# A change to a kernel

A Trainium2 kernel in Tile. Each change is traced through the code before it is run; then its result is given, and at the end why.

## The inputs

From the reference program:

~~~python
D_MODEL = 1024
BATCH = 1
SEQ = 2048
DEPTH = 1
PLE_DIM = 256
ATT_HEADS = 8
ATT_KV_HEADS = 2
HEAD_DIM = 64
WINDOW = 128
BLOCK = 128
D_ATT = ATT_HEADS * HEAD_DIM
D_KV = ATT_KV_HEADS * HEAD_DIM
D_RNN = D_MODEL - D_ATT
RNN_BLOCKS = 8
RNN_BLOCK_DIM = D_RNN // RNN_BLOCKS
RNN_CONV = 4
LRU_C = 8.0
D_MIX = D_ATT + D_RNN
D_IN = D_ATT + 2 * D_KV + 2 * D_RNN
D_FF = 3 * D_MODEL
FFN_CONV = 3
LN_EPS = 1e-5
ALPHA = float((2 * DEPTH) ** 0.25)
BETA = float((8 * DEPTH) ** -0.25)
kernel_name = "hymba_swa_sink_rglru_convglu_deepnorm"
_first_inputs = setup_inputs
_narrow_inputs = setup_inputs
~~~

The reference program's inputs, by name, type and shape:

~~~text
x: float32 [1, 2048, 1024]
p: float32 [1, 1, 2048, 256]
w_in: float32 [1, 1024, 1792]
attn_sinks: float32 [1, 8]
rnn_conv_w: float32 [1, 4, 512]
rnn_conv_b: float32 [1, 512]
gate_a_w: float32 [1, 8, 64, 64]
gate_a_b: float32 [1, 512]
gate_x_w: float32 [1, 8, 64, 64]
gate_x_b: float32 [1, 512]
lru_lambda: float32 [1, 512]
w_out: float32 [1, 1024, 1024]
ln1_g: float32 [1, 1024]
ln1_b: float32 [1, 1024]
w_ffn_up: float32 [1, 1024, 6144]
ffn_conv_w: float32 [1, 3, 3072]
ffn_conv_b: float32 [1, 3072]
w_ffn_down: float32 [1, 3072, 1024]
ple_gate_w: float32 [1, 1024, 1024]
ple_gate_b: float32 [1, 1024]
ple_proj: float32 [1, 256, 1024]
ln2_g: float32 [1, 1024]
ln2_b: float32 [1, 1024]
~~~

## The kernel

This version passes the check below. Lines that stand in the diff are not repeated here, as marked.

~~~python
from contextlib import ExitStack
import concourse.bass as bass
import concourse.tile as tile
from concourse import mybir
from concourse.masks import make_identity
from concourse._compat import with_exitstack
F32 = mybir.dt.float32
F32R = mybir.dt.float32r
U32 = mybir.dt.uint32
AF = mybir.ActivationFunctionType
ALU = mybir.AluOpType
AX = mybir.AxisListType
P = 128
T = 512
NCH = 4
DM = 1024
NF = 24
# ... lines 18 to 26 stand in the diff
def f(ap):
    return ap.bitcast(F32)
@with_exitstack
def kernel_body(
    ctx: ExitStack,
    tc: tile.TileContext,
    xt: bass.AP,
    xn: bass.AP,
    pt: bass.AP,
    w: bass.AP,
    gw: bass.AP,
    par: bass.AP,
    rows: bass.AP,
    sinks: bass.AP,
    out: bass.AP,
):
    nc = tc.nc
# ... lines 44 to 64 stand in the diff
        return t.rearrange("p (h s) -> p h s", h=4)
    def split_ps(src, hi, lo, scale=None):
        if scale is None:
            ACT.copy(hi, src)
            DVE.tensor_tensor(lo, src, f(hi), ALU.subtract)
        else:
            ACT.activation(hi, src, AF.Copy, scale=scale)
            DVE.scalar_tensor_tensor(lo, src, scale, f(hi), ALU.mult, ALU.subtract)
    def order(i, earlier):
        for e in earlier:
            tc.add_manual_dep(
                i.ins, e.ins.name,
                mybir.DependencyInfo(mybir.DependencyClass.NoSync, mybir.DependencyReason.DATA),
                reason="issue order")
        return i
    fences = [[], []]
    def fence():
        if fences[1]:
            fences[:] = [fences[1], []]
    def act(*a, **k):
        i = order(ACT.activation(*a, **k), fences[0])
        fences[1].append(i)
# ... lines 87 to 125 stand in the diff
        lam = sm("s4", 4)
        DVE.tensor_scalar(lam, pc(C_LAM, 4), -1.0, None, ALU.mult)
        ab = sm("s4", 4)
        DVE.tensor_tensor(ab, lam, pc(C_LAM, 4), ALU.max)
        ey = sm("s4", 4)
        act(ey, ab, AF.Exp, scale=-1.0)
        fence()
        y2 = cst.tile([P, 4], F32, tag="y2", name="y2")
        DVE.tensor_scalar(y2, ey, 2.0, None, ALU.add)
        zr = cst.tile([P, 4], F32, tag="zr", name="zr")
        DVE.reciprocal(zr, y2)
        DVE.tensor_tensor(zr, zr, ey, ALU.mult)
        z2 = cst.tile([P, 4], F32, tag="z2", name="z2")
        DVE.tensor_tensor(z2, zr, zr, ALU.mult)
        ser = cst.tile([P, 4], F32, tag="ser", name="ser")
        DVE.tensor_scalar(ser, z2, 1.0 / 19.0, 1.0 / 17.0, ALU.mult, ALU.add)
        for k in (15, 13, 11, 9, 7, 5, 3, 1):
            DVE.tensor_tensor(ser, ser, z2, ALU.mult)
            DVE.tensor_scalar(ser, ser, 1.0 / k, None, ALU.add)
        DVE.tensor_tensor(ser, ser, zr, ALU.mult)
        relu = sm("s4", 4)
        DVE.tensor_scalar(relu, lam, 0.0, None, ALU.max)
        sp = cst.tile([P, 4], F32, tag="sp", name="sp")
# ... lines 149 to 166 stand in the diff
        DVE.bn_aggr(mv, st)
        rs = sm("rs", 2)
        act(rs[:, 0:1], mv[:, 1:2], AF.Sqrt, bias=epst)
# ... lines 170 to 223 stand in the diff
                s = slice((2 * j + kind) * P, (2 * j + kind + 1) * P)
                mm3(pg, gwh[:, s], gwl[:, s], xch, xcl, True, True, after)
                act(dst, pg, AF.Sigmoid, bias=pc(bc + j))
            DVE.tensor_tensor(xcs[j], xcs[j], gi, ALU.mult)
            act(rt[:, 1, :], rt[:, 0, :], AF.Tanh, scale=p4sp[:, j:j + 1])
            rts.append(rt)
        for j in range(4):
            px = bank("acc")
            done = first_stage(px, W_IN + 6 + j, xh, xl)
            if c == 0 and j == 0:
                SP.dma_start(prm, par)
# ... lines 235 to 245 stand in the diff
            xch = tm("pch", F32R)
            xcl = tm("pcl", F32R)
            ACT.copy(xch, xc)
            DVE.tensor_tensor(xcl, xc, f(xch), ALU.subtract)
            xcs.append(xc)
            xsp.append((xch, xcl))
            if c == 0 and j == 0:
                gst = wst_p.tile([P, 1024], F32, tag="wst", name=nm("wst"))
                SP.dma_start(gst, gw)
            if c == 0 and j == 1:
                split_sb(gst, gwh, gwl)
            if j > 1:
                gates(j - 2, done[2:3])
        if c > 0:
            for t in (*kk, *kl):
                DVE.tensor_copy(t[:, 0:P], f(t[:, T:T + P]))
            for t in vs:
                DVE.tensor_copy(t[:, 0, :], f(t[:, 4, :]))
        pk = bank("a")
        done = first_stage(pk, W_IN + 0, xh, xl)
        for g in range(2):
            gp, op = HALF[g], HALF[1 - g]
            split_ps(pk[gp], kk[g][gp, P:], kl[g][gp, P:])
            DVE.tensor_copy(kk[g][op, P:], f(kk[g][gp, P:]))
            DVE.tensor_copy(kl[g][op, P:], f(kl[g][gp, P:]))
        gates(2, done[2:3])
        pv = bank("a")
        done = first_stage(pv, W_IN + 1, xh, xl)
        gates(3, done[2:3])
        fence()
        for j in range(4):
            act(rts[j][:, 1, :], rts[j][:, 1, :], AF.Sqrt)
        fence()
        for j in range(4):
            act(rts[j][:, 0, :], rts[j][:, 0, :], AF.Exp, scale=m8sp[:, j:j + 1])
        for j in range(4):
            a, s, xc = rts[j][:, 0, :], rts[j][:, 1, :], xcs[j]
            DVE.scalar_tensor_tensor(s, a, 1.0, s, ALU.add, ALU.mult)
            DVE.tensor_tensor(s, s, xc, ALU.mult)
            DVE.tensor_tensor_scan(xc, a, s, htail[:, j:j + 1], ALU.mult, ALU.add)
# ... lines 286 to 292 stand in the diff
            for g in range(2):
                gp, op = HALF[g], HALF[1 - g]
                split_ps(pq[gp], qs_[g][gp, j, :], qs_[g][op, j, :], scale=0.125)
            if j == 0:
                vtp = bank("b")
                for n in range(4):
                    order(PE.transpose(vtp[:, n * P:(n + 1) * P], vt[:, n * P:(n + 1) * P], ident), done[-1:])
                vb = tm("P")
                ACT.copy(vb, vtp)
                for g in range(2):
                    split_sb(v4(vb)[:, :, 64 * g:64 * g + 64], vs[g][:, 1:5, 0:64], vs[g][:, 1:5, 64:128])
        def scores(n, g):
            first_block = c == 0 and n == 0
            qs = slice(n * P, (n + 1) * P)
            k0 = P if first_block else 0
            mx = sm("mx", 4)
            scs = []
            for hb in range(2):
                sc = bank(("sc", "acc")[g])
                scv = sc.rearrange("p (h s) -> p h s", h=2)
                group = []
                for hh in range(2):
                    j = 2 * hb + hh
                    ks = slice(n * P + k0, n * P + 256)
                    o = scv[:, hh, k0:]
                    order(PE.matmul(o, qs_[g][:, j, qs], kk[g][:, ks], start=True, stop=False), group)
                    group = [PE.matmul(o, qs_[g][:, j, qs], kl[g][:, ks], start=False, stop=True)]
                prev = neg.unsqueeze(1).broadcast_to([P, 2, P]) if first_block else scv[:, :, 0:P]
                DVE.copy_predicated(scv[:, :, P:], upper.bitcast(U32).unsqueeze(1).broadcast_to([P, 2, P]), prev)
                DVE.tensor_reduce(mx[:, 2 * hb:2 * hb + 2], scv[:, :, P:], AX.X, ALU.max)
                scs.append(scv)
            return scs, mx, group
        def softmax(g, scs, mx):
            snkg = snk[:, 4 * g:4 * g + 4]
            nmx = sm("nmx", 4)
            DVE.scalar_tensor_tensor(nmx, mx, -1.0, nsnk[:, 4 * g:4 * g + 4], ALU.mult, ALU.min)
            es = sm("es", 4)
            DVE.tensor_tensor(es, snkg, nmx, ALU.add)
            act(es, es, AF.Exp)
            sums = sm("sums", 4)
            pe = tm("P")
            pev = v4(pe)
            for j in range(4):
                act(pev[:, j, :], scs[j // 2][:, j % 2, P:], AF.Exp,
                    bias=nmx[:, j:j + 1], accum_out=sums[:, j:j + 1])
            DVE.tensor_tensor(sums, sums, es, ALU.add)
            rin = sm("rin", 4)
            DVE.reciprocal(rin, sums)
            DVE.tensor_tensor(pev, pev, rin.unsqueeze(2).broadcast_to([P, 4, P]), ALU.mult)
            ptp = bank("b")
            for j in range(4):
                PE.transpose(ptp[:, j * P:(j + 1) * P], pe[:, j * P:(j + 1) * P], ident)
            ph = tm("ph", F32R)
            pl = tm("pl", F32R)
            split_ps(ptp, ph, pl)
            return ph, pl
        def weigh(n, g, ph, pl, after):
            first_block = c == 0 and n == 0
            qs = slice(n * P, (n + 1) * P)
            gp = HALF[g]
            pch = tm("pch", F32R)
            pcl = tm("pcl", F32R)
            for src, dst in ((ph, pch), (pl, pcl)):
                POOL.affine_select(out=v4(dst), in_=v4(f(src)), compare_op=ALU.is_ge, fill=0.0,
                                   base=0, pattern=[[0, 4], [1, P]], channel_multiplier=-1)
            po = bank("b")
            vc, vp = vs[g][:, n + 1, :], vs[g][:, n, :]
            order(PE.matmul(po, vc, pch, start=True, stop=False), after)
            PE.matmul(po, vc, pcl, start=False, stop=first_block)
            if not first_block:
                for t in (ph, pl):
                    POOL.affine_select(out=v4(t), in_=v4(f(t)), compare_op=ALU.is_gt, fill=0.0,
# ... lines 365 to 371 stand in the diff
            ACT.copy(ah, v4(at)[gp])
            DVE.tensor_tensor(al, v4(at)[gp], f(ah), ALU.subtract)
        items = [(n, g) for n in range(4) for g in range(2)]
        live, last_scores = {}, []
        for i in range(len(items) + LAG):
            sc_ = scores(*items[i]) if i < len(items) else (None, None, [])
            last_scores = sc_[2] or last_scores
            if i >= LAG:
                weigh(*items[i - LAG], *live.pop(i - LAG), sc_[2])
            if i < len(items):
                live[i] = softmax(items[i][1], sc_[0], sc_[1])
        ges = []
        for j in range(4):
            pg = bank("a")
            first_stage(pg, W_IN + 10 + j, xh, xl)
            if j % 2 == 0:
                gpair = tm("ln", cols=1024)
            ge = gpair[:, (j % 2) * 512:(j % 2) * 512 + 512]
            ACT.copy(ge, pg)
            ges.append(ge)
        fence()
        for j in range(4):
            ge = ges[j]
            act(ge, ge, AF.Gelu_apprx_tanh)
            DVE.tensor_tensor(ge, ge, xcs[j], ALU.mult)
            ACT.copy(mxh[1][:, j, :], ge)
# ... lines 398 to 404 stand in the diff
        g1, b1 = load_rows(0), load_rows(1)
        for dh in range(2):
            accs = [bank(("a", "acc")[t_ // 2]) for t_ in range(NTOK)]
            ws = [wunit(W_OUT + 4 * dh + u) for u in range(4)]
# ... lines 409 to 447 stand in the diff
            ws = [wunit(W_PG + 4 * dh + u) for u in range(4)]
            for t_ in range(NTOK):
# ... lines 450 to 513 stand in the diff
            ffn_conv_w, ffn_conv_b, w_ffn_down, ple_gate_w, ple_gate_b, ple_proj,
            ln2_g, ln2_b):
    import numpy as np
    A = lambda a: np.asarray(a)
    x2, p2 = A(x)[0], A(p)[0, 0]
    xt = x2.T.reshape(8, P, NCH, T).transpose(2, 1, 0, 3)
    xn = x2.reshape(NCH, NTOK, P, DM)
    pt = p2.T.reshape(2, P, NCH, T).transpose(2, 1, 0, 3)
    heads = np.concatenate([np.r_[j * 64:(j + 1) * 64, (4 + j) * 64:(5 + j) * 64] for j in range(4)])
    cols = np.concatenate([np.arange(512, 640), np.arange(640, 768), heads, np.arange(768, 1792)])
    def mtiles(m):
        k, n = m.shape
        return m.reshape(k // P, P, n // P, P).transpose(2, 1, 0, 3).reshape(n // P, P, 1024)
    def ktiles(m):
        k, n = m.shape
        return m.reshape(k // 256, 2, P, n // 512, 512).transpose(3, 0, 2, 1, 4).reshape(-1, P, 1024)
    up = mtiles(A(w_ffn_up)[0]).reshape(2, NF, P, 1024).transpose(1, 0, 2, 3).reshape(2 * NF, P, 1024)
    rows_out = np.concatenate([heads, np.arange(512, 1024)])
    w = np.concatenate([
        mtiles(A(w_in)[0][:, cols]),
        ktiles(A(w_out)[0][rows_out]),
        up,
        ktiles(A(w_ffn_down)[0]),
        ktiles(A(ple_gate_w)[0]),
        ktiles(A(ple_proj)[0]),
    ])
    ga, gx = A(gate_a_w)[0], A(gate_x_w)[0]
    gw = np.zeros((P, 8, P), ga.dtype)
    for j in range(4):
        for kind, g in enumerate((ga, gx)):
            for b in range(2):
                gw[64 * b:64 * b + 64, 2 * j + kind, 64 * b:64 * b + 64] = g[2 * j + b]
    ch = lambda a, n: A(a).reshape(-1, n, P).transpose(2, 1, 0).reshape(P, -1)
    par = np.concatenate([
        ch(A(rnn_conv_w)[0], 4), ch(A(rnn_conv_b)[0], 4), ch(A(gate_a_b)[0], 4),
        ch(A(gate_x_b)[0], 4), ch(A(lru_lambda)[0], 4), ch(A(ffn_conv_w)[0], NF),
        ch(A(ffn_conv_b)[0], NF)], axis=1)
    rows = np.stack([A(ln1_g)[0], A(ln1_b)[0], A(ple_gate_b)[0], A(ln2_g)[0], A(ln2_b)[0]])
    got = dict(xt=xt, xn=xn, pt=pt, w=w, gw=gw.reshape(P, 1024), par=par, rows=rows,
               sinks=A(attn_sinks))
    return {k: np.ascontiguousarray(v) for k, v in got.items()}
def kernel(**inputs):
    import concourse.bacc as _bacc
    from concourse.bass_utils import run_bass_kernel_spmd as _run
    nc = _bacc.Bacc("TRN2", target_bir_lowering=False, num_devices=1)
    laid = _layout(**inputs)
    arrays, args = {}, []
    for name in _INS:
        a = laid[name]
        arrays[f"in_{name}_dram"] = a
        args.append(nc.dram_tensor(f"in_{name}_dram", a.shape, mybir.dt.from_np(a.dtype), kind="ExternalInput").ap())
    args.append(nc.dram_tensor("out_0_dram", (NCH * T, DM), F32, kind="ExternalOutput").ap())
    with tile.TileContext(nc) as tc:
        kernel_body(tc, *args)
    r = _run(nc, [arrays], core_ids=[0])
    return r.results[0]["out_0_dram"].reshape(1, NCH * T, DM)
~~~

## The check

Each version is built for the chip and then run in the instruction-level simulator with its race detector on. The run must end, and the outputs must be finite and agree with the reference within bounds. A version can fail by a data race, a semaphore race, a deadlock, NaN or inf, wrong values, a read of memory that it has not written, or a refusal by the build. The simulator fills memory that was never written with NaN and refuses most reads of bytes that still belong to an earlier tile. Tile gives a tile its slot at its first write; tiles of one tag take their slots in the order in which the code first writes them, while other ready work may be reordered; a deadlock over slots is found when the kernel is built. The race detector takes semaphore waits and drains, with what follows from them, as order. Queue order serves between TensorE's matmuls and transposes, except in the row-tile case below; on another engine it does not order a compute instruction's write after an earlier compute instruction's read, whatever the distance. It also counts as data races, when nothing orders them, two engines on one PSUM bank and 32-partition quadrant, reads included; two matmuls from different row tiles of one tiling mode into one bank and quadrant; and two Pool instructions in which different Q7 cores both read or both write the same 16 partitions, the cores being counted from each operand's start partition. A wait on an engine's compute instruction covers its earlier compute instructions. Most reads of SBUF or PSUM bytes last written under another tensor's name are refused, padding included.

## Change 1, to the kernel above

~~~diff
--- before.py
+++ after.py
@@ -18,9 +18,11 @@
 NTOK = T // P
 HALF = (slice(0, 64), slice(64, 128))
 LAG = 3
-XB = T + 32
+XB = T + 8
+N8 = 13
 ALPHA = float(2.0 ** 0.25)
 EPS = 1e-5
+HX = ("B11", "T2", "B21", "T1", "T3", "T4", "B22")
 W_IN, W_OUT, W_UP, W_DOWN, W_PG, W_PP = 0, 14, 22, 70, 94, 102
 C_CW, C_CB, C_BA, C_BX, C_LAM, C_FW, C_FB = 0, 16, 20, 24, 28, 32, 104
 NPAR = 128
@@ -44,21 +46,26 @@
     ACT, DVE, POOL, PE, SP = nc.scalar, nc.vector, nc.gpsimd, nc.tensor, nc.sync
     cst = ctx.enter_context(tc.tile_pool(name="cst", bufs=1))
     wst_p = ctx.enter_context(tc.tile_pool(name="wst", bufs=3))
-    wsp_p = ctx.enter_context(tc.tile_pool(name="wsp", bufs=4))
-    t1_p = ctx.enter_context(tc.tile_pool(name="t1", bufs=4))
-    t2_p = ctx.enter_context(tc.tile_pool(name="t2", bufs=6))
-    r_p = ctx.enter_context(tc.tile_pool(name="r", bufs=4))
+    wb_p = ctx.enter_context(tc.tile_pool(name="wb", bufs=8))
+    h_p = ctx.enter_context(tc.tile_pool(name="h", bufs=N8))
     tmp = ctx.enter_context(tc.tile_pool(name="tmp", bufs=2))
+    xb_p = ctx.enter_context(tc.tile_pool(name="xb", bufs=2))
     sml = ctx.enter_context(tc.tile_pool(name="sml", bufs=4))
     ps = ctx.enter_context(tc.tile_pool(name="ps", bufs=2, space=bass.MemoryType.PSUM))
+    dr = ctx.enter_context(tc.tile_pool(name="dr", bufs=1, space=bass.MemoryType.DRAM))
     uid = [0]
     def nm(s):
         uid[0] += 1
         return f"{s}_{uid[0]}"
     def bank(tag):
         return ps.tile([P, 512], F32, tag=tag, name=nm(tag), bufs=2)
-    def tm(tag, dt=F32, cols=512, bufs=2):
-        return tmp.tile([P, cols], dt, tag=tag, name=nm(tag), bufs=bufs)
+    BUFS = dict(xc=3, xd=1, r=4)
+    def row():
+        return xb_p.tile([P, XB], F32, tag="xb", name=nm("xb"))
+    def tm(tag, dt=F32, cols=512):
+        return tmp.tile([P, cols], dt, tag=tag, name=nm(tag), bufs=BUFS.get(tag, 2))
+    def h8(name, shape, dt=F32R):
+        return h_p.tile(shape, dt, tag="h", name=nm(name))
     def sm(tag, cols):
         return sml.tile([P, cols], F32, tag=tag, name=nm(tag))
     def v4(t):
@@ -87,39 +94,36 @@
     def split_sb(src, hi, lo, eng=None):
         ACT.copy(hi, src)
         (eng or DVE).tensor_tensor(lo, src, f(hi), ALU.subtract)
-    turn = [0]
-    def wunit(i, spread=False):
+    def wblock(src, eng=None):
+        b = wb_p.tile([P, 2, 512], F32R, tag="wb", name=nm("wb"))
+        split_sb(src, b[:, 0, :], b[:, 1, :], eng)
+        return b
+    def wraw(i):
         st = wst_p.tile([P, 1024], F32, tag="wst", name=nm("wst"))
         SP.dma_start(st, w[i])
-        wh = wsp_p.tile([P, 1024], F32R, tag="wh", name=nm("wh"))
-        wl = wsp_p.tile([P, 1024], F32R, tag="wl", name=nm("wl"))
-        turn[0] += spread
-        split_sb(st, wh, wl, POOL if spread and turn[0] % 3 == 0 else DVE)
-        return wh, wl
-    def mm3(o, ah, al, bh, bl, first, last, after=()):
-        order(PE.matmul(o, ah, bh, start=first, stop=False), after)
-        PE.matmul(o, ah, bl, start=False, stop=False)
-        return PE.matmul(o, al, bh, start=False, stop=last)
+        return st
+    def wunit(i):
+        st = wraw(i)
+        return [wblock(st[:, h * 512:h * 512 + 512]) for h in range(2)]
+    def mm3(o, ah, al, bh, bl, first, last, after=(), more=False):
+        order(PE.matmul(o, ah, bh, start=first, stop=False, skip_group_check=more), after)
+        PE.matmul(o, ah, bl, start=False, stop=False, skip_group_check=more)
+        return PE.matmul(o, al, bh, start=False, stop=last, skip_group_check=more)
     ident = cst.tile([P, P], F32, tag="ident", name="ident")
     make_identity(nc, ident)
+    prm = cst.tile([P, NPAR], F32, tag="prm", name="prm")
     upper = cst.tile([P, P], F32, tag="upper", name="upper")
     POOL.memset(upper, 0.0)
     POOL.affine_select(out=upper, in_=upper, compare_op=ALU.is_ge, fill=1.0, base=0,
                        pattern=[[-1, P]], channel_multiplier=1)
     neg = cst.tile([P, P], F32, tag="neg", name="neg")
     POOL.memset(neg, -1.0e30)
-    prm = cst.tile([P, NPAR], F32, tag="prm", name="prm")
-    def pc(c, n=1):
-        return prm[:, c:c + n]
-    gwh = cst.tile([P, 1024], F32R, tag="gwh", name="gwh")
-    gwl = cst.tile([P, 1024], F32R, tag="gwl", name="gwl")
-    kk = [cst.tile([P, P + T], F32R, tag=f"kk{g}", name=f"kk{g}") for g in range(2)]
-    kl = [cst.tile([P, P + T], F32R, tag=f"kl{g}", name=f"kl{g}") for g in range(2)]
-    vs = [cst.tile([P, 5, P], F32R, tag=f"vs{g}", name=f"vs{g}") for g in range(2)]
     snk = cst.tile([P, 8], F32, tag="snk", name="snk")
     nsnk = cst.tile([P, 8], F32, tag="nsnk", name="nsnk")
     epst = cst.tile([P, 9], F32, tag="epst", name="epst")[:, 0:1]
     POOL.memset(epst, EPS)
+    def pc(c, n=1):
+        return prm[:, c:c + n]
     m8sp = cst.tile([P, 4], F32, tag="m8sp", name="m8sp")
     p4sp = cst.tile([P, 4], F32, tag="p4sp", name="p4sp")
     def decay_rates():
@@ -149,18 +153,20 @@
         DVE.scalar_tensor_tensor(sp, ser, 2.0, relu, ALU.mult, ALU.add)
         DVE.tensor_scalar(m8sp, sp, -8.0, None, ALU.mult)
         DVE.tensor_scalar(p4sp, sp, 4.0, None, ALU.mult)
-    xtail = cst.tile([P, 4, 3], F32, tag="xtail", name="xtail")
-    POOL.memset(xtail, 0.0)
-    htail = cst.tile([P, 4], F32, tag="htail", name="htail")
-    POOL.memset(htail, 0.0)
     gtail = cst.tile([P, NF, 2], F32, tag="gtail", name="gtail")
     POOL.memset(gtail, 0.0)
+    def scratch(name, shape, dt):
+        return dr.tile(shape, dt, tag=name, name=name)
+    rsd = [scratch(f"rsd{i}", [P, DM], F32) for i in range(NCH * NTOK)]
+    hfd = [scratch(f"hfd{s}", [P, 8, T], F32) for s in range(2)]
+    gd = [[scratch(f"gd{s}_{k}", [P, 4, 2 * T], F32) for k in range(NF // 4)] for s in range(2)]
+    hxd = [{n: scratch(f"hx{n}_{s}", [P, 2, 4, T], F32) for n in HX} for s in range(2)]
     def load_rows(i):
-        t = tmp.tile([P, 1024], F32, tag="ln", name=nm("ln"), bufs=2)
+        t = tm("ln", cols=1024)
         SP.dma_start(t, rows[i:i + 1].broadcast_to([P, 1024]))
         return t
     def layer_norm(rt, gt, bt):
-        st = sml.tile([P, 2, 6], F32, tag="st", name=nm("st"))
+        st = sml.tile([P, 2, 6], F32, tag="st", name=nm("st"), bufs=2)
         for h in range(2):
             DVE.bn_stats(st[:, h, :], rt[:, h * 512:(h + 1) * 512])
         mv = sm("mv", 2)
@@ -170,54 +176,75 @@
         DVE.reciprocal(rs[:, 1:2], rs[:, 0:1])
         DVE.scalar_tensor_tensor(rt, rt, mv[:, 0:1], gt, ALU.subtract, ALU.mult)
         DVE.scalar_tensor_tensor(rt, rt, rs[:, 1:2], bt, ALU.mult, ALU.add)
+    kv = [h8("kv", [P, 1920]) for _ in range(2)]
+    kk = [t[:, 0:P + T] for t in kv]
+    kl = [t[:, P + T:2 * (P + T)] for t in kv]
+    vs = [t[:, 2 * (P + T):].rearrange("p (n d) -> p n d", n=5) for t in kv]
+    gwt = h8("gw", [P, 2, 1024])
+    gwh, gwl = gwt[:, 0, :], gwt[:, 1, :]
+    xtail = cst.tile([P, 4, 3], F32, tag="xtail", name="xtail")
+    POOL.memset(xtail, 0.0)
+    htail = cst.tile([P, 4], F32, tag="htail", name="htail")
+    POOL.memset(htail, 0.0)
+    have_h = []
+    hx = [{}, {}]
+    def load_hx(s2, names, earlier):
+        for n in names:
+            hx[s2][n] = []
+            for m in range(2):
+                if (n, m) == (HX[-1], 1):
+                    ts = [tm(("pch", "pcl")[k % 2], F32R) for k in range(4)]
+                    for k in range(4):
+                        order(POOL.dma_start(f(ts[k]), hxd[s2][n][:, m, k, :]), earlier)
+                else:
+                    t = h8(n, [P, 4, T])
+                    order(POOL.dma_start(f(t), hxd[s2][n][:, m]), earlier)
+                    ts = [t[:, k, :] for k in range(4)]
+                hx[s2][n].append(ts)
     for c in range(NCH):
-        def t_pair(pool, tag):
-            hs = [pool.tile([P, 4, T], F32R, tag=tag, name=nm(tag + "h")) for _ in range(2)]
-            ls = [pool.tile([P, 4, T], F32R, tag=tag, name=nm(tag + "l")) for _ in range(2)]
-            return hs, ls
-        xh, xl = t_pair(t1_p, "t1")
+        def t_pair(name):
+            return [[h8(name + m, [P, 4, T]) for _ in range(2)] for m in "hl"]
+        xh, xl = t_pair("x")
         def x_flat(u):
             return [t[u // 2][:, 2 * (u % 2):2 * (u % 2) + 2, :].rearrange("p k t -> p (k t)") for t in (xh, xl)]
         ready = {}
         if c == 0:
-            st = [r_p.tile([P, 1024], F32, tag="r", name=nm("xst")),
+            st = [tm("r", cols=1024),
                   wst_p.tile([P, 1024], F32, tag="wst", name=nm("wst"))]
-            wh0 = wsp_p.tile([P, 1024], F32R, tag="wh", name=nm("wh"))
-            wl0 = wsp_p.tile([P, 1024], F32R, tag="wl", name=nm("wl"))
-            ready[W_IN + 6] = (wh0, wl0)
             xd = x_flat(0)
+            ready[W_IN + 6] = []
             for h in range(2):
                 hs = slice(h * 512, h * 512 + 512)
                 SP.dma_start(st[0][:, hs], xt[c, :, h, :])
                 SP.dma_start(st[1][:, hs], w[W_IN + 6][:, hs])
-                for t, (hi, lo) in zip(st, (xd, (wh0, wl0))):
-                    split_sb(t[:, hs], hi[:, hs], lo[:, hs])
+                split_sb(st[0][:, hs], xd[0][:, hs], xd[1][:, hs])
+                ready[W_IN + 6].append(wblock(st[1][:, hs]))
         for u in range(c == 0, 4):
             if c == 0:
-                st = r_p.tile([P, 1024], F32, tag="r", name=nm("xst"))
+                st = tm("r", cols=1024)
             else:
                 st = wst_p.tile([P, 1024], F32, tag="wst", name=nm("wst"))
-            SP.dma_start(st.rearrange("p (k t) -> p k t", k=2), xt[c, :, 2 * u:2 * u + 2, :])
+            order(SP.dma_start(st.rearrange("p (k t) -> p k t", k=2), xt[c, :, 2 * u:2 * u + 2, :]), have_h)
             hi, lo = x_flat(u)
             for h in range(2 - (c > 0)):
                 hs = slice(h * 512, 1024 if c else h * 512 + 512)
                 split_sb(st[:, hs], hi[:, hs], lo[:, hs])
-        def first_stage(o, unit, bh, bl, spread=False):
-            wh, wl = ready.get(unit) or wunit(unit, spread)
+        def first_stage(o, unit, bh, bl):
+            wb = ready.get(unit) or wunit(unit)
             marks = []
             for k in range(8):
-                s = slice(k * P, (k + 1) * P)
-                i = mm3(o, wh[:, s], wl[:, s], bh[k // 4][:, k % 4, :], bl[k // 4][:, k % 4, :],
+                b, s = wb[k // 4], slice((k % 4) * P, (k % 4) * P + P)
+                i = mm3(o, b[:, 0, s], b[:, 1, s], bh[k // 4][:, k % 4, :], bl[k // 4][:, k % 4, :],
                         k == 0, k == 7)
                 marks.append(i)
             return marks
-        mxh, mxl = t_pair(t2_p, "t2")
+        mxh, mxl = t_pair("m")
         if c == 0:
             ready[W_IN + 7] = wunit(W_IN + 7)
         rts, xcs, xsp = [], [], []
         def gates(j, after):
             xch, xcl = xsp[j]
-            rt = r_p.tile([P, 2, T], F32, tag="r", name=nm("rt"))
+            rt = tm("r", cols=1024).rearrange("p (a t) -> p a t", a=2)
             gi = tm("P")
             for kind, dst, bc in ((0, rt[:, 0, :], C_BA), (1, gi, C_BX)):
                 pg = bank("b")
@@ -235,11 +262,11 @@
                 SP.dma_start(snk, sinks.broadcast_to([P, 8]))
                 DVE.tensor_scalar(nsnk, snk, -1.0, None, ALU.mult)
                 decay_rates()
-            xb = tm("xb", cols=XB)
+            xb = row()
             POOL.tensor_copy(xb[:, 0:3], xtail[:, j, :])
             ACT.copy(xb[:, 3:3 + T], px)
             POOL.tensor_copy(xtail[:, j, :], xb[:, T:T + 3])
-            xc = tm("xc", bufs=4)
+            xc = tm("xc" if j < 3 else "xd")
             ACT.activation(xc, px, AF.Identity, bias=pc(C_CB + j), scale=pc(C_CW + 4 * j + 3))
             for t_ in (2, 1, 0):
                 DVE.scalar_tensor_tensor(xc, xb[:, t_:t_ + T], pc(C_CW + 4 * j + t_), xc, ALU.mult, ALU.add)
@@ -286,7 +313,7 @@
             POOL.tensor_copy(htail[:, j:j + 1], xc[:, T - 1:T])
         vt = tm("P")
         ACT.copy(vt, pv)
-        qs_ = [t2_p.tile([P, 4, T], F32R, tag="t2", name=nm("q")) for _ in range(2)]
+        qs_ = [h8("q", [P, 4, T]) for _ in range(2)]
         for j in range(4):
             pq = bank(("a", "acc")[j % 2])
             done = first_stage(pq, W_IN + 2 + j, xh, xl)
@@ -365,7 +392,7 @@
                                        base=0, pattern=[[0, 4], [-1, P]], channel_multiplier=1)
                 PE.matmul(po, vp, ph, start=False, stop=False)
                 PE.matmul(po, vp, pl, start=False, stop=True)
-            at = tm("xb", cols=XB)[:, 0:T]
+            at = row()[:, 0:T]
             ACT.copy(at[0:64], po[64:128])
             DVE.tensor_tensor(at[gp], po[0:64], at[0:64], ALU.add)
             ah, al = mxh[0][gp, :, qs], mxl[0][gp, :, qs]
@@ -398,7 +425,7 @@
             DVE.tensor_tensor(mxl[1][:, j, :], ge, f(mxh[1][:, j, :]), ALU.subtract)
         rs = []
         for t_ in range(NTOK):
-            rt = r_p.tile([P, DM], F32, tag="r", name=nm("r"))
+            rt = tm("r", cols=DM)
             SP.dma_start(rt, xn[c, t_])
             rs.append(rt)
         fence()
@@ -409,39 +436,66 @@
             for t_ in range(NTOK):
                 ts_ = slice(t_ * P, (t_ + 1) * P)
                 for k in range(8):
-                    wh, wl = ws[k // 2]
-                    s = slice((k % 2) * 512, (k % 2) * 512 + 512)
-                    mm3(accs[t_], mxh[k // 4][:, k % 4, ts_], mxl[k // 4][:, k % 4, ts_],
-                        wh[:, s], wl[:, s], k == 0, k == 7, last_scores)
+                    b = ws[k // 2][k % 2]
+                    mixed = mm3(accs[t_], mxh[k // 4][:, k % 4, ts_], mxl[k // 4][:, k % 4, ts_],
+                        b[:, 0, :], b[:, 1, :], k == 0, k == 7, last_scores)
                 d = rs[t_][:, dh * 512:(dh + 1) * 512]
                 DVE.scalar_tensor_tensor(d, d, ALPHA, accs[t_], ALU.mult, ALU.add)
-        hh_, hl_ = t_pair(t1_p, "t1")
+        hh_, hl_ = t_pair("h")
+        hf = [h8("hf", [P, 4, T], F32) for _ in range(2)]
         for t_ in range(NTOK):
             layer_norm(rs[t_], g1, b1)
             for u in range(2):
                 tp = bank("b")
                 for m in range(4):
                     k = 4 * u + m
-                    PE.transpose(tp[:, m * P:(m + 1) * P], rs[t_][:, k * P:(k + 1) * P], ident)
+                    have_h = [PE.transpose(tp[:, m * P:(m + 1) * P], rs[t_][:, k * P:(k + 1) * P], ident)]
                 tpv = tp.rearrange("p (m t) -> p m t", m=4)
                 split_ps(tpv, hh_[u][:, :, t_ * P:(t_ + 1) * P], hl_[u][:, :, t_ * P:(t_ + 1) * P])
+                ACT.copy(hf[u][:, :, t_ * P:(t_ + 1) * P], tpv)
+        if c == NCH - 1:
+            load_hx(0, HX[:1], last_scores)
+            load_hx(0, HX[1:3], [mixed])
+        s2 = c // 2
+        if c % 2 == 0:
+            for u, n in enumerate(("B11", "B21")):
+                for m, t in enumerate((hh_[u], hl_[u])):
+                    POOL.dma_start(hxd[s2][n][:, m], f(t))
+                POOL.dma_start(hfd[s2][:, 4 * u:4 * u + 4], hf[u])
+        else:
+            for m, t in enumerate((hh_[1], hl_[1])):
+                POOL.dma_start(hxd[s2]["B22"][:, m], f(t))
+        def combine(kt):
+            b12, b22 = hf[0][:, kt, :], hf[1][:, kt, :]
+            b11, b21 = row()[:, 0:T], row()[:, 0:T]
+            SP.dma_start(b11, hfd[s2][:, kt, :])
+            SP.dma_start(b21, hfd[s2][:, 4 + kt, :])
+            t3, t1, t2, t4 = (tm(t) for t in ("xc", "xc", "xc", "xd"))
+            DVE.tensor_tensor(t3, b22, b12, ALU.subtract)
+            DVE.tensor_tensor(t1, b12, b11, ALU.subtract)
+            DVE.tensor_tensor(t2, t3, b11, ALU.add)
+            DVE.tensor_tensor(t4, b21, t2, ALU.subtract)
+            for n, t in (("T2", t2), ("T1", t1), ("T3", t3), ("T4", t4)):
+                hi, lo = tm("pch", F32R), tm("pcl", F32R)
+                split_sb(t, hi, lo)
+                POOL.dma_start(hxd[s2][n][:, 0, kt, :], f(hi))
+                POOL.dma_start(hxd[s2][n][:, 1, kt, :], f(lo))
         fence()
         bg = load_rows(2)
         st = wst_p.tile([P, 1024], F32, tag="wst", name=nm("wst"))
         SP.dma_start(st.rearrange("p (k t) -> p k t", k=2), pt[c])
-        pt2 = t2_p.tile([P, 4, T], F32R, tag="t2", name=nm("pt2"))
+        pt2 = h8("pt", [P, 4, T])
         pth, ptl = pt2[:, 0:2, :], pt2[:, 2:4, :]
         split_sb(st, pth.rearrange("p k t -> p (k t)"), ptl.rearrange("p k t -> p (k t)"))
         for dh in range(2):
             pps = []
-            wh, wl = wunit(W_PP + dh)
+            wp = wunit(W_PP + dh)
             ds_ = slice(dh * 512, (dh + 1) * 512)
             for t_ in range(NTOK):
                 ts_ = slice(t_ * P, (t_ + 1) * P)
                 pp = bank("a")
                 for k in range(2):
-                    s = slice(k * 512, (k + 1) * 512)
-                    mm3(pp, pth[:, k, ts_], ptl[:, k, ts_], wh[:, s], wl[:, s], k == 0, k == 1)
+                    mm3(pp, pth[:, k, ts_], ptl[:, k, ts_], wp[k][:, 0, :], wp[k][:, 1, :], k == 0, k == 1)
                 pr = tm(("ph", "pl")[t_ % 2])
                 ACT.copy(pr, pp)
                 pps.append(pr)
@@ -450,64 +504,184 @@
                 ts_ = slice(t_ * P, (t_ + 1) * P)
                 acc = bank("acc")
                 for k in range(8):
-                    wh, wl = ws[k // 2]
-                    s = slice((k % 2) * 512, (k % 2) * 512 + 512)
-                    mm3(acc, hh_[k // 4][:, k % 4, ts_], hl_[k // 4][:, k % 4, ts_],
-                        wh[:, s], wl[:, s], k == 0, k == 7)
+                    b = ws[k // 2][k % 2]
+                    gated = mm3(acc, hh_[k // 4][:, k % 4, ts_], hl_[k // 4][:, k % 4, ts_],
+                        b[:, 0, :], b[:, 1, :], k == 0, k == 7)
                 sg = tm("P")
                 DVE.tensor_tensor(sg, acc, bg[:, ds_], ALU.add)
                 act(sg, sg, AF.Sigmoid)
                 DVE.tensor_tensor(sg, sg, pps[t_], ALU.mult)
                 d = rs[t_][:, ds_]
                 DVE.scalar_tensor_tensor(d, d, ALPHA, sg, ALU.mult, ALU.add)
+                if dh == 1:
+                    POOL.dma_start(rsd[c * NTOK + t_], rs[t_])
+                if c % 2 and t_ % 2 != dh:
+                    combine(2 * dh + t_ // 2)
+            if c == NCH - 1 and dh == 0:
+                load_hx(0, HX[3:], [gated])
         fence()
-        gat = [t2_p.tile([P, 4, T], F32, tag="t2", name=nm("gat")) for _ in range(NF // 4)]
-        for ft in range(NF):
-            pg = bank("a")
-            first_stage(pg, W_UP + 2 * ft, hh_, hl_, True)
-            gb = tm("xb", cols=XB)
-            POOL.tensor_copy(gb[:, 0:2], gtail[:, ft, :])
-            ACT.copy(gb[:, 2:2 + T], pg)
-            POOL.tensor_copy(gtail[:, ft, :], gb[:, T:T + 2])
-            pu = bank("b")
-            first_stage(pu, W_UP + 2 * ft + 1, hh_, hl_, True)
-            gc = gat[ft // 4][:, ft % 4, :]
-            DVE.tensor_scalar(gc, gb[:, 2:2 + T], pc(C_FW + 3 * ft + 2), pc(C_FB + ft), ALU.mult, ALU.add)
+    later = []
+    def product(o, b, x, first):
+        for k in range(4):
+            s = slice(k * P, k * P + P)
+            mm3(o, b[:, 0, s], b[:, 1, s], x[0][k], x[1][k], first and k == 0, k == 3, more=True)
+    def up(s2):
+        x = hx[s2]
+        def conv(gc, src, xb, ft):
+            ACT.activation(gc, src, AF.Identity, bias=pc(C_FB + ft), scale=pc(C_FW + 3 * ft + 2))
             for t_ in (1, 0):
-                DVE.scalar_tensor_tensor(gc, gb[:, t_:t_ + T], pc(C_FW + 3 * ft + t_), gc, ALU.mult, ALU.add)
+                DVE.scalar_tensor_tensor(gc, xb[:, t_:t_ + T], pc(C_FW + 3 * ft + t_), gc, ALU.mult, ALU.add)
             act(gc, gc, AF.Gelu_apprx_tanh)
-            DVE.tensor_tensor(gc, gc, pu, ALU.mult)
-        accs = [[bank(tag) for _ in range(2)] for tag in ("acc", "sc", "a", "b")]
-        for kp in range(NF // 2):
-            gs = []
-            for k in range(2):
-                ft = 2 * kp + k
-                gh, gl = tm(("ph", "pch")[k], F32R), tm(("pl", "pcl")[k], F32R)
-                split_sb(gat[ft // 4][:, ft % 4, :], gh, gl)
-                gs.append((gh, gl))
-            for dh in range(2):
-                wh, wl = wunit(W_DOWN + 12 * dh + kp, True)
-                for t_ in range(NTOK):
-                    ts_ = slice(t_ * P, (t_ + 1) * P)
-                    for k in range(2):
-                        s = slice(k * 512, k * 512 + 512)
-                        mm3(accs[t_][dh], gs[k][0][:, ts_], gs[k][1][:, ts_], wh[:, s], wl[:, s],
+        def begin(ft):
+            rg, rv = wraw(W_UP + 2 * ft), wraw(W_UP + 2 * ft + 1)
+            a11, a12, a21, a22 = rg[:, 0:512], rg[:, 512:1024], rv[:, 0:512], rv[:, 512:1024]
+            s1, s2_, s4 = tm("xc"), tm("xc"), tm("xc")
+            DVE.tensor_tensor(s1, a21, a22, ALU.add)
+            w1 = wblock(a11)
+            DVE.tensor_tensor(s2_, s1, a11, ALU.subtract)
+            w6 = wblock(s2_)
+            w2 = wblock(a12)
+            w5 = wblock(s1)
+            DVE.tensor_tensor(a21, a11, a21, ALU.subtract)
+            w7 = wblock(a21)
+            w4 = wblock(a22)
+            DVE.tensor_tensor(s4, a12, s2_, ALU.subtract)
+            w3 = wblock(s4)
+            v = dict(ft=ft, w=(w1, w2, w3, w4, w5, w6, w7))
+            v["A"] = bank("a")
+            product(v["A"], w1, x["B11"], True)
+            v["p1"] = tm("P")
+            ACT.copy(v["p1"], v["A"])
+            return v
+        def middle(v):
+            ft, (w1, w2, w3, w4, w5, w6, w7) = v["ft"], v["w"]
+            p1 = v["p1"]
+            v["B"], v["C"] = bank("b"), bank("acc")
+            product(v["B"], w6, x["T2"], True)
+            v["u2"] = tm("ph")
+            DVE.tensor_tensor(v["u2"], v["B"], p1, ALU.add)
+            product(v["A"], w2, x["B21"], False)
+            xb = row()
+            POOL.tensor_copy(xb[:, 0:2], gtail[:, ft, :])
+            ACT.copy(xb[:, 2:2 + T], v["A"])
+            POOL.tensor_copy(gtail[:, ft, :], xb[:, T:T + 2])
+            v["gc"] = tm("pl")
+            conv(v["gc"], v["A"], xb, ft)
+            product(v["C"], w5, x["T1"], True)
+            product(v["B"], w7, x["T3"], False)
+            u3 = tm("xd")
+            DVE.tensor_tensor(u3, v["B"], p1, ALU.add)
+            v["val"] = tm("ph")
+            DVE.tensor_tensor(v["val"], v["C"], u3, ALU.add)
+        def end(v):
+            ft, (w1, w2, w3, w4, w5, w6, w7) = v["ft"], v["w"]
+            o = gd[s2][ft // 4][:, ft % 4, :]
+            product(v["B"], w4, x["T4"], False)
+            v1 = tm("xd")
+            DVE.tensor_tensor(v1, v["B"], v["p1"], ALU.add)
+            DVE.tensor_tensor(v["gc"], v["gc"], v1, ALU.mult)
+            SP.dma_start(o[:, 0:T], v["gc"])
+            product(v["C"], w3, x["B22"], False)
+            xb = row()
+            POOL.tensor_copy(xb[:, 0:2], gtail[:, ft, :])
+            g2 = xb[:, 2:2 + T]
+            DVE.tensor_tensor(g2, v["C"], v["u2"], ALU.add)
+            if s2 == 0:
+                POOL.tensor_copy(gtail[:, ft, :], xb[:, T:T + 2])
+            gc = tm("r", cols=1024)[:, 0:T]
+            conv(gc, g2, xb, ft)
+            DVE.tensor_tensor(gc, gc, v["val"], ALU.mult)
+            SP.dma_start(o[:, T:2 * T], gc)
+        with tc.manual_schedule(engines={mybir.EngineType.PE}):
+            v = begin(0)
+            middle(v)
+            while later:
+                later.pop(0)()
+            for ft in range(1, NF):
+                v2 = begin(ft)
+                end(v)
+                v = v2
+                middle(v)
+            end(v)
+    def down(s2):
+        marks = []
+        graws = {}
+        rows2 = load_rows(3), load_rows(4)
+        for ch in range(2):
+            c = 2 * s2 + ch
+            accs = [[bank(tag) for _ in range(2)] for tag in ("sc", "a", "b", "acc")]
+            rs = []
+            def gated_pair(kp):
+                if kp % 2 == 0:
+                    graws[0] = h8("graw", [P, 4, T], F32)
+                    order(SP.dma_start(graws[0], gd[s2][kp // 2][:, :, ch * T:ch * T + T]), marks[-3:-2])
+                b = h8("gb", [P, 2, 2, T])
+                for k in range(2):
+                    src = graws[0][:, 2 * (kp % 2) + k, :]
+                    order(ACT.copy(b[:, k, 0, :], src), marks[-2:-1])
+                    DVE.tensor_tensor(b[:, k, 1, :], src, f(b[:, k, 0, :]), ALU.subtract)
+                return b
+            def sums(kp, t_, dh, gb, wb):
+                ts_ = slice(t_ * P, (t_ + 1) * P)
+                for k in range(2):
+                    i = mm3(accs[t_][dh], gb[:, k, 0, ts_], gb[:, k, 1, ts_], wb[k][:, 0, :], wb[k][:, 1, :],
                             kp == 0 and k == 0, kp == NF // 2 - 1 and k == 1)
-        fence()
-        g2, b2 = load_rows(3), load_rows(4)
-        for t_ in range(NTOK):
-            for dh in range(2):
-                d = rs[t_][:, dh * 512:(dh + 1) * 512]
-                DVE.tensor_tensor(d, d, accs[t_][dh], ALU.add)
-            last = c == NCH - 1 and t_ == NTOK - 1
-            layer_norm(rs[t_], g2, b2)
-            o = out[(c * NTOK + t_) * P:(c * NTOK + t_ + 1) * P, :]
-            if last:
-                for h in range(2):
-                    SP.dma_start(o[:, h * 512:(h + 1) * 512], rs[t_][:, h * 512:(h + 1) * 512])
-            else:
-                SP.dma_start(o, rs[t_])
-        fence()
+                return i
+            def norm(t_, rs=rs, c=c):
+                layer_norm(rs[t_], *rows2)
+                o = out[(c * NTOK + t_) * P:(c * NTOK + t_ + 1) * P, :]
+                if c == NCH - 1 and t_ == NTOK - 1:
+                    for h in range(2):
+                        SP.dma_start(o[:, h * 512:(h + 1) * 512], rs[t_][:, h * 512:(h + 1) * 512])
+                else:
+                    SP.dma_start(o, rs[t_])
+            for kp in range(NF // 2 - 2):
+                gb = gated_pair(kp)
+                for dh in range(2):
+                    wb = wunit(W_DOWN + 12 * dh + kp)
+                    for t_ in range(NTOK):
+                        i = sums(kp, t_, dh, gb, wb)
+                    if dh == 0:
+                        marks.append(i)
+                if kp == 1:
+                    while later:
+                        later.pop(0)()
+                if kp == NF // 4:
+                    for t_ in range(NTOK):
+                        rt = tm("r", cols=DM)
+                        SP.dma_start(rt, rsd[c * NTOK + t_])
+                        rs.append(rt)
+                    if c == 1:
+                        load_hx(1, HX[:4], marks[-1:])
+            gbs, wbs = {}, {}
+            for kp in range(NF // 2 - 2, NF // 2):
+                gbs[kp] = gated_pair(kp)
+                marks.append(marks[-1])
+                for dh in range(2):
+                    wbs[kp, dh] = wunit(W_DOWN + 12 * dh + kp)
+            fence()
+            for t_ in range(NTOK):
+                for kp, dh in wbs:
+                    i = sums(kp, t_, dh, gbs[kp], wbs[kp, dh])
+                for dh in range(2):
+                    d = rs[t_][:, dh * 512:(dh + 1) * 512]
+                    DVE.tensor_tensor(d, d, accs[t_][dh], ALU.add)
+                if c == NCH - 1 or t_ < 2:
+                    norm(t_)
+            marks.append(i)
+            fence()
+            if c == 1:
+                load_hx(1, HX[4:], marks[-2:-1])
+            if c < NCH - 1:
+                def rest(norm=norm):
+                    fence()
+                    norm(2)
+                    norm(3)
+                    fence()
+                later.append(rest)
+    for s2 in range(2):
+        up(s2)
+        down(s2)
 _INS = ["xt", "xn", "pt", "w", "gw", "par", "rows", "sinks"]
 def _layout(x, p, w_in, attn_sinks, rnn_conv_w, rnn_conv_b, gate_a_w, gate_a_b,
             gate_x_w, gate_x_b, lru_lambda, w_out, ln1_g, ln1_b, w_ffn_up,
~~~

### Trace

1. The hunks, in order.
- Constants: `XB = T + 8`, `N8 = 13`, and `HX`, seven operand names.
- Pools: `wb` (8), `h` (13 slots, one tag "h"), `xb` (2) and DRAM `dr`. `BUFS = dict(xc=3, xd=1, r=4)`; other `tmp` tags keep 2.
- Weights: `wblock` splits 512 columns into one [P,2,512] tile; `mm3` gains `skip_group_check`.
- Constants and DRAM scratch `rsd`, `hfd`, `gd`, `hxd`; `kv` and `gw` move to tag "h".
- `load_hx`: DRAM to SBUF, mostly tag "h"; the last half goes to tags "pch" and "pcl".
- Chunk loop: x, m, q, h, hf, pt all in tag "h"; `combine` makes T1 to T4; residuals go to `rsd`.
- The FFN leaves the loop as `up(s2)` (seven products in banks a, b, acc) and `down(s2)` (eight banks).

2. Space, per partition in bytes.
- wst 3·4096 = 12288; wb 8·4096 = 32768; h 13·8192 = 106496.
- tmp: r 16384, P 4096, xc 6144, xd 2048, pch/pcl/ph/pl 16384, ln 8192, in all 53248.
- xb 2·2080 = 4160. sml with 32-byte rounding: eight tags ·4·32 = 1024, plus st 2·64 = 128.
- cst: ident, prm, upper, neg 2048; snk, nsnk 64; epst 64; m8sp, p4sp 64; five series tiles 160; gtail 192; xtail 64; htail 32, in all 2688.
- Sum 212800. The Trainium skill's SBUF page gives about 208 KiB usable, 212992. It fits, with a small margin. PSUM is four tags of two banks, exactly eight.

3. Are the seven products algebraically right? S1 = a21+a22, S2 = S1−a11, S4 = a12−S2, and w7 = a11−a21. `combine` gives T1 = b12−b11, T3 = b22−b12, T2 = T3+b11, T4 = b21−T2. This is Winograd's form: C11 = P1+P2; U2 = P1+P6; the second gate is U2+P5+P3, and `end` adds w3 into C on top of w5 and then `u2`. The value halves are U3+P4 and U3+P5 with U3 = P1+P6+P7. Every sum matches, with the weight rows as the split output halves. The arithmetic closes.

4. Does adding to a bank after it was read lose the sum? `product(v["A"], w2, x["B21"], False)` starts nothing, and its bank holds only P1. By the skill's PSUM page, a matmul without `first_mm` adds where the bit is set, and a synchronised read in the middle of a group is allowed. Bank tiles are separate, so no other start clears it.

5. Do 13 "h" slots suffice for the first part of a chunk? kv 2 + gw 1 + x 4 + q 2 + m 4 = 13. Later kv 2 + gw 1 + m 4 + hh 4 + hf 2 = 13. Both fit exactly. For c = 0 to 2, no `load_hx` is issued inside the loop. Chunk 1 runs `combine(0)` to `combine(3)` with pch and pcl recycling as soon as their DMA out ends.

6. Chunk 3, in code order. kv and gw are dead after attention. hh 4, hf 2, then B11, T2 and B21 take 6, making 12; pt makes 13. The order edges `last_scores` and `mixed` point to earlier matmuls, so this much goes through.

7. Next, in dh = 0, `if c % 2 and t_ % 2 != dh: combine(2 * dh + t_ // 2)` runs at t_ = 1 and 3: combine(0) and combine(1). At the end of dh = 0, `load_hx(0, HX[3:], [gated])` runs. In dh = 1, t_ = 0 and 2 give combine(2) and combine(3). So two combines stand in the code after that load.

8. What does that load take? T1, T3 and T4 take six "h" tiles, B22's first half one. B22's second half is `ts = [tm(("pch", "pcl")[k % 2], F32R) for k in range(4)]`: two pch tiles and two pcl tiles. Both tags have 2 slots. All four tiles are first written by DMAs whose stated order edge is only `gated` of dh = 0.

9. When are those four released? They are x[1][0..3] in `product(v["C"], w3, x["B22"], False)`, run by `end(v)` for each of 24 ft. So pch and pcl are full until the last `end` of `up(0)`.

10. What does combine(2) need? It takes xc three times (t3, t1, t2) and xd once, then `hi, lo = tm("pch", F32R), tm("pcl", F32R)`, whose first writer is `ACT.copy(hi, src)`. Tiles of one tag are first written in code order, so this pch tile comes after the two of B22. It waits for the end of `up(0)`.

11. Can `up(0)` run meanwhile? `begin(0)` takes `s1, s2_, s4 = tm("xc"), tm("xc"), tm("xc")`. xc has 3 slots, and they stand in code order after the six of combine(2) and combine(3). In combine(2), t2 is read by the first blocked split, and t1 and t3 by later ones, so none of its three xc slots is released. combine(3)'s t3 cannot be written, and `begin(0)`'s s1 cannot either. w5 is `wblock(s1)`, w6 needs `s2_`. Thus `up(0)` waits on xc, xc on combine(2), combine(2) on pch, and pch on the end of `up(0)`. That is a closed cycle.

12. Could reordering break it? A later combine's pch could be written before B22's tiles only against the order of one tag. Other ready work moving ahead frees neither pch nor xc. A second lock stands beside it: combine(3) must read hf before its 2 "h" slots free, so of seven late "h" tiles only five slots (hh 4, pt 1) appear, and half of T4 and B22's first half have no slot.

13. The remaining places, briefly. For s2 = 1, `load_hx(1, HX[4:], ...)` in `down(0)` also fills pch and pcl, but no `combine` follows it, so that one does not lock. `row()` has 2 slots; combine(3)'s b11 and b21 follow the release of combine(2)'s pair, which are read before the block. DRAM scratch `hxd[0]` was written in chunks 0 and 1, before its loads.

14. Weighing: space, algebra and the accumulate path hold on the printed lines. The pch/xc cycle depends on no timing, only on the code order of tiles in a tag, and the build meets it while giving out slots. The forecast is a deadlock found at build, with a small space margin as the other danger.

Verdict before the run: it deadlocks (chance of passing: 8 in 100).

### Result

The version deadlocked.

~~~text
DeadlockException: Deadlock detected!
Tile xc_1548_8157 (needed by I-8161, InstTensorTensor from kernel.py::474) is waiting for a slot of tag 'xc' of pool 'tmp' (bufs=3); all of that tag's slots are held by xc_1530_8059, xc_1531_8060, xc_1532_8061.
Tile pch_1534_8067 (needed by I-8069, InstTensorCopy from kernel.py::95) is waiting for a slot of tag 'pch' of pool 'tmp' (bufs=2); all of that tag's slots are held by pch_1499_7940, pch_1501_7942.
Tile xb_1579_8297 (needed by I-8298, InstTensorCopy from kernel.py::565) is waiting for a slot of tag 'xb' of pool 'xb' (bufs=2); all of that tag's slots are held by xb_1546_8153, xb_1547_8154.
Tile wst_1584_8336 (needed by I-8337, InstDMACopy from kernel.py::103) is waiting for a slot of tag 'wst' of pool 'wst' (bufs=3); all of that tag's slots are held by wst_1562_8222, wst_1563_8224, wst_1583_8334.
Tile ln_2961_17304 (needed by I-17305, InstDMACopy from kernel.py::166) is waiting for a slot of tag 'ln' of pool 'tmp' (bufs=2); all of that tag's slots are held by ln_2138_11847, ln_2139_11849.
Tile T4_1497_7936 (needed by I-7937, InstDMACopy from kernel.py::201) is waiting for a slot of tag 'h' of pool 'h' (bufs=13); all of that tag's slots are held by B11_1424_7637, B11_1425_7639, B21_1428_7645, B21_1429_7647, T1_1492_7926, T1_1493_7928, T2_1426_7641, T2_1427_7643, T3_1494_7930, T3_1495_7932, T4_1496_7934, hf_1402_7531, hf_1403_7532.
If the tiles on a line above must be live at the same time, raise bufs= for their tag or give some of them another tag.
  line 740, in kernel: with tile.TileContext(nc) as tc:
~~~

## Trying a fix

Steps 8 to 12 found it: pch_1499 and pch_1501 are B22's tiles, pch_1534 is combine(2)'s, xc_1530 to xc_1532 its t3, t1 and t2, and xc_1548 combine(3)'s. T4_1497 lacks a slot while hf_1402 and hf_1403 wait for combine(3). The load belongs after both combines.

~~~diff
--- before.py
+++ after.py
@@ -518,5 +518,5 @@
                 if c % 2 and t_ % 2 != dh:
                     combine(2 * dh + t_ // 2)
-            if c == NCH - 1 and dh == 0:
+            if c == NCH - 1 and dh == 1:
                 load_hx(0, HX[3:], [gated])
         fence()
~~~

With the load after dh = 1, all four combines take their pch and pcl first. B11, T2 and B21 keep six h slots; hh, hf and pt release seven, just what T1, T3, T4 and half of B22 need. In up, seven weight blocks plus the next w1 make eight. The rest has not been built or run to its end, so a later deadlock, a race or the small space margin remain the risks. Chance of passing: 73 in 100.

The patched version passed the check.

The pass confirms that `up(0)` no longer waits on itself, and that space and the rest of the schedule hold in this check; the patched version was not run on a chip. The patch cures the fault by moving the load behind combine(2) and combine(3). It gives up an early load of the first half of T1 into pt's slot during dh = 1, since the order edge is now dh = 1's `gated`. No other place needs mending.

## Why change 1 failed

The rule comes from the check text: tiles of one tag are first written in code order, and the build finds a cycle of slots. So long-lived tiles that hold all the slots of a shared tag block every later tile of that tag until one of them has had its last reader. Before the change there was no `load_hx` and no `combine`, and the printed pch and pcl tiles were read within their own stage.

The build stops while the instructions are being ordered, so no program exists and nothing reaches a chip.

The trace in hindsight. The forecast was right, by the right cause. Steps 8 to 11 decided it. The message shows the holders of pch and xc; it has no line for pcl. Step 2's 212800 bytes recount correctly, and the patched version's build settles the space doubt. Step 12's slot count is right: hh 4 and pt 1 give five, and the message shows T1, T3 and one T4 in them.

Step 12 is false in "A second lock stands beside it": the h wait ends when combine(3) reads `hf`, and combine(3) is held by the pch block alone, so it is a branch of the one cycle. The patched version lacks it, because the load follows the combines. Steps 3 and 4 are supported by that version's passing.

To carry over. When a prefetch takes slots of a shared temporary tag and holds them to a later phase, list every tile of that tag written after it in code order before that phase ends, and check whether the phase waits on any of them.
